# A change to a kernel

A Trainium2 kernel in raw Bass. Each change is traced through the code before it is run; then its result is given, and at the end why.

## The inputs

From the reference program:

~~~python
D_MODEL = 1024
BATCH = 1
SEQ = 256
DEPTH = 2
GRID_W = 64
CTX_LEN = 256
EPS = 1e-6
A_WIDTH = 512
A_GROUPS = 4
A_GROUP_DIM = A_WIDTH // A_GROUPS
A_CHUNK = 128
B_HEADS = 8
B_Q_LORA = 384
B_KV_LORA = 256
B_NOPE = 64
B_ROPE = 32
B_VDIM = 64
B_BLOCK = 128
ROPE_BASE = 10000.0
ROPE_FREQS = B_ROPE // 4
MLA_SCALE = (B_NOPE + B_ROPE) ** -0.5
C_HEADS = 8
C_HEAD = 64
C_WIDTH = C_HEADS * C_HEAD
C_DECAY_LORA = 64
C_AAA_LORA = 64
C_GATE_LORA = 128
C_N_DIR = 2
C_GN_EPS = 64e-5
DECAY_SCALE = 0.6065306597126334
B_COLS = B_Q_LORA + B_KV_LORA + B_ROPE
C_COLS = 3 * C_WIDTH + C_N_DIR * C_DECAY_LORA + C_N_DIR * C_AAA_LORA + C_GATE_LORA
A_COLS = 2 * A_WIDTH
G_COLS = 3 * D_MODEL
IN_COLS = B_COLS + C_COLS + A_COLS + G_COLS
Q_SL = slice(0, B_Q_LORA)
KV_SL = slice(B_Q_LORA, B_Q_LORA + B_KV_LORA)
KR_SL = slice(B_Q_LORA + B_KV_LORA, B_COLS)
C_SL = slice(B_COLS, B_COLS + C_COLS)
A_SL = slice(B_COLS + C_COLS, B_COLS + C_COLS + A_COLS)
N_EXPERTS = 16
TOP_K = 2
~~~

The reference program's inputs, by name, type and shape:

~~~text
x: float32 [1, 256, 1024]
c: float32 [1, 1024]
ctx: float32 [1, 256, 1024]
c_ctx: float32 [1024]
mod_w: float32 [2, 1024, 6144]
mod_b: float32 [2, 6144]
norm1_g: float32 [2, 1024]
norm2_g: float32 [2, 1024]
w_in: float32 [2, 1024, 6688]
a_v_gain: float32 [2, 512]
a_ws: float32 [2, 4, 128, 128]
a_bs: float32 [2, 4, 128]
b_q_norm: float32 [2, 384]
b_w_uq: float32 [2, 384, 768]
b_kv_norm: float32 [2, 256]
b_w_ukv: float32 [2, 256, 1024]
c_mu: float32 [2, 1920]
c_w0: float32 [2, 2, 512]
c_w2: float32 [2, 2, 64, 512]
c_a0: float32 [2, 2, 512]
c_a2: float32 [2, 2, 64, 512]
c_g2: float32 [2, 128, 512]
c_k_k: float32 [2, 512]
c_k_a: float32 [2, 512]
c_r_k: float32 [2, 8, 64]
c_gn_g: float32 [2, 512]
c_gn_b: float32 [2, 512]
w_up_a: float32 [2, 512, 1024]
w_up_b: float32 [2, 512, 1024]
w_up_c: float32 [2, 512, 1024]
w_o: float32 [2, 1024, 1024]
router_w: float32 [1024, 16]
router_b: float32 [16]
moe_w1: float32 [2, 16, 1024, 512]
moe_w3: float32 [2, 16, 1024, 512]
moe_w2: float32 [2, 16, 512, 1024]
final_g: float32 [1024]
~~~

## The kernel

This version passes the check below. Parts that the changes do not touch are left out, as marked.

~~~python
from contextlib import ExitStack
import numpy as np
import concourse.bass as bass
from concourse import mybir
F32 = mybir.dt.float32
ACT = mybir.ActivationFunctionType
ALU = mybir.AluOpType
AX = mybir.AxisListType
P = 128
DEPTH = 2
D = 1024
KT = D // P
CTX = 256
LAT = 256
TOK = CTX + LAT
NT = TOK // P
# ... lines 17 to 21 left out
NOPE, ROPE, VD = 64, 32, 64
QK = NOPE + ROPE
QL, KVL = 384, 256
MLA_SCALE = float((NOPE + ROPE) ** -0.5)
CW = 512
CH = 64
STEPS = TOK // CH
HS = 4
HU = 2
# ... lines 31 to 42 stand in the diff
    d, t = row // CH, row % CH
    same = d[:, None] == d[None, :]
    fwd = d[:, None] == 0
    before = np.where(fwd, t[:, None] < t[None, :], t[:, None] > t[None, :]) & same
    equal = np.eye(P, dtype=bool)
# ... lines 48 to 53 stand in the diff
    c[C_NDT] = -(before & block).astype(np.float32)
    c[C_ND] = c[C_NDT].T
    c[C_NO] = -(before & ~block).astype(np.float32).T
    for dd in range(2):
        for half in range(2):
            for i in range(CH):
                c[C_S00 + 2 * dd + half, dd * CH + i, half * CH + i] = 1.0
# ... lines 61 to 70 left out
def rope_tables():
    nf = ROPE // 4
    tok = np.arange(LAT)
    pos = np.stack([tok // 64, tok % 64], 0).astype(np.float32)
    inv = np.power(np.float32(10000.0), -np.arange(nf, dtype=np.float32) / nf)
    out = np.zeros((P, 2, LAT), np.float32)
    for ax in range(2):
        ang = pos[ax][None, :] * inv[:, None]
        for half in range(2):
            r = ax * 2 * nf + half * nf
            out[64 + r:64 + r + nf, 0] = np.cos(ang)
            out[96 + r:96 + r + nf, 1] = np.sin(ang) * (-1.0 if half == 0 else 1.0)
    return out
SHARED = {
# ... lines 85 to 103 stand in the diff
class Signals:
    def __init__(self, ctx, nc, known):
        self.ctx, self.nc, self.known = ctx, nc, known
        self.sems, self.count, self.at = {}, {}, {}
    def sem(self, name):
        name = SEMAPHORE.get(name, name)
        if name not in self.sems:
            self.sems[name] = self.ctx.enter_context(self.nc.semaphore(name))
            self.count[name] = 0
        return self.sems[name]
    def out(self, name, *key, by=1):
        s = self.sem(name)
# ... lines 116 to 119 left out
    def skip(self, name, n):
        self.sem(name)
        self.count[name] += n
    def got(self, name, *key):
        value = self.known[(name, *key)] if self.known is not None else 1
        return self.sem(name), value
# ... lines 126 to 149 left out
def build(nc, w, out, known):
    with ExitStack() as ctx:
        def sb(name, shape):
            return ctx.enter_context(nc.sbuf_tensor(name, shape, F32))
        sg = Signals(ctx, nc, known)
        OUT, GOT = sg.out, sg.got
# ... lines 156 to 159 left out
        con = sb("con", [P, NCONST, P])
        small = sb("small", [P, 150])
        vec = sb("vec", [P, NVEC])
        rep = sb("rep", [P, 4, CW])
        lora = sb("lora", [P, 3, CW])
        misc = sb("misc", [P, 2, CW])
        bias2 = misc[0:2, :, :]
        cs = misc[:, 0, :].rearrange("p (a t) -> p a t", a=2)
        bs = sb("bs", [P, 4, P])
        ws = sb("ws", [P, 4, P])
        rw = sb("rw", [P, KT, NE])
        rb = sb("rb", [P, NE])
        cc = sb("cc", [P, KT, 2])
        ca = sb("ca", [P, KT, 2])
        mod = sb("mod", [P, 48, 2])
        gain = sb("gain", [P, 2, KT, 2])
        mu2 = sb("mu2", [P, 2, 15])
        eps = sb("eps", [P, 2])
# ... lines 178 to 184 stand in the diff
        def view(at, *dims):
            n = int(np.prod(dims))
            a = arena[:, at:at + n]
            if len(dims) == 2:
# ... lines 189 to 231 left out
        at = view(4096, 4, 512)
        vsq = view(6144, 512)
        mg = view(0, KT, 512)
        sgm = view(4096, 2, 3, 512)
# ... lines 236 to 245 stand in the diff
            return CTX if l == DEPTH - 1 else 0
        def chunk_start(c, d):
            n = CTX // CH
# ... lines 249 to 251 left out
        def in_turn(make):
            flows = [make(s) for s in range(2)]
            done = False
            while not done:
                for f in flows:
# ... lines 257 to 264 stand in the diff
            sp.dma_start(x[:, :, :], w["x"]).then_inc(*OUT("x_in", by=16))
            for dst, name in ((con[:, :, :], "con"), (small[:, :], "small"), (cs[64:P, :, :], "cs"), (rw[:, :, :], "rw"),
                              (rb[:, :], "rb"), (cc[:, :, :], "cc")):
# ... lines 268 to 299 stand in the diff
        @block.tensor
        def _(pe):
            def weights(*key):
                pe.wait_ge(*GOT(f"slot{slot_of[key]}", *key))
                return ring[:, slot_of[key], :]
# ... lines 305 to 311 stand in the diff
                mm.then_inc(*OUT("norm_summed", l, which))
            def full(dst, wt, rhs, n, t0):
                for k in range(n):
                    mm = pe.matmul(dst, wt[:, k * P:(k + 1) * P], rhs[:, k, t0:TOK], start=(k == 0), stop=(k == n - 1))
                return mm
# ... lines 317 to 323 stand in the diff
                    for q in range(4):
                        wt = weights("mod", l, 4 * n + q)
                        for i in range(2):
# ... lines 327 to 329 left out
                        mm.then_inc(*OUT("chunk_used", "mod", l, 4 * n + q))
                for j in range(48):
                    if j % 4 == 0:
                        pe.wait_ge(*GOT("mod_row", l, j // 4))
# ... lines 334 to 339 stand in the diff
                    wt = weights("zc", l, i)
                    if i >= 2:
                        pe.wait_ge(*GOT("raw_copied", l, i - 2))
                    full(ps[:, i % 2, :], wt, h, KT, 0).then_inc(*OUT("chunk_used", "zc", l, i))
                for f in range(4):
# ... lines 345 to 347 left out
                    pe.matmul(ps[:, 2 + f % 2, :], C(C_BONE), kks[:, f % 2, :], start=True, stop=True) \
                        .then_inc(*OUT("kk_summed", l, f))
# ... lines 350 to 598 left out
            def gmlp(l):
# ... lines 600 to 602 left out
                for i in range(4):
                    wt = weights("zu", l, i)
                    if i >= 2:
                        pe.wait_ge(*GOT("u_gelu", l, i - 2))
                    full(ps[:, 4 + i % 2, t0:TOK], wt, h, KT, t0).then_inc(*OUT("chunk_used", "zu", l, i))
# ... lines 608 to 614 left out
                pe.wait_ge(*GOT("v_normed", l, NT - 1))
                pe.wait_ge(*GOT("u_gelu", l, 3))
                for g in range(4):
# ... lines 618 to 620 left out
                    mm.then_inc(*OUT("mixed", l, g))
            def merge(l):
                t0 = t0_of(l)
                pe.wait_ge(*GOT("ya_done", l, 3))
                pe.wait_ge(*GOT("v_normed", l, NT - 1))
                for j in range(KT):
                    for g in range(3):
                        wt = weights("gate", l, j, g)
                        if j:
                            pe.wait_ge(*GOT("gated", l, j - 1, g))
                        full(ps[:, g, t0:TOK], wt, h, KT, t0).then_inc(*OUT("chunk_used", "gate", l, j, g))
                    for g in range(3):
# ... lines 633 to 635 left out
                        if j:
                            pe.wait_ge(*GOT("merged", l, j - 1, 4))
                        for k in range(4):
                            mm = pe.matmul(ps[:, 3 + g, t0:TOK], wt[:, at_ + k * P:at_ + (k + 1) * P], y[:, 4 * g + k, t0:TOK],
                                           start=(k == 0), stop=(k == 3))
                        if g:
                            mm.then_inc(*OUT("chunk_used", "up", l, j, g // 2))
                pe.wait_ge(*GOT("merged", l, KT - 1, 4))
# ... lines 644 to 650 stand in the diff
                pe.wait_ge(*GOT("h_done", l, 1))
                for t in range(t0 // P, NT):
                    for k in range(KT):
# ... lines 654 to 693 stand in the diff
                rwkv_inputs(l)
                in_turn(lambda s: rwkv_flow(l, s))
                rwkv_readout(l)
                attention_inputs(l)
# ... lines 698 to 705 left out
        def _(act):
            def A_(o, i, f, **kw):
                return act.activation(o, i, f, **kw)
            def norm(l, which):
# ... lines 710 to 720 stand in the diff
                act.wait_ge(*GOT("norm_summed", l, which))
                act.wait_ge(*GOT("eps_set"))
                A_(rt[:, t0:], ps[:, 7, t0:], ACT.Sqrt, bias=eps[:, 0:1], scale=1.0 / D).then_inc(*OUT("norm_rooted", l, which))
                if l == DEPTH:
                    return
                for k in range(KT):
                    act.wait_ge(*GOT("x_scaled", l, which, k))
                    for s in range(t0 // CTX, 2):
                        v = h[:, k, s * CTX:(s + 1) * CTX]
                        ins = A_(v, v, ACT.Identity, scale=gain[:, which, k, s:s + 1],
                                bias=mod[:, 24 * which + k, s:s + 1])
                        ins.then_inc(*(OUT("h_done", l, which) if k == KT - 1 and s == 1 else OUT("h_part", l, which, k, s)))
            def copy(o, i):
                return A_(o, i, ACT.Copy)
            def rwkv_inputs(l):
# ... lines 736 to 743 left out
                for f in range(4):
                    act.wait_ge(*GOT("kk_clamped", l, f))
                    A_(kks[:, f % 2, :], kks[:, f % 2, :], ACT.Sqrt).then_inc(*OUT("kk_rooted", l, f))
# ... lines 747 to 751 left out
            def rwkv_step(l, c, s):
# ... lines 753 to 769 left out
                for q in range(2):
                    A_(t.tok[q], ps[:, C_, q * 256:(q + 1) * 256], ACT.Tanh, scale=0.5).then_inc(*OUT("tanhed", *k, q))
# ... lines 772 to 777 left out
                A_(t.tok[4], ps[:, D_, 0:256], ACT.Exp, scale=DECAY).then_inc(*OUT("exps", *k, 0))
                A_(t.tok[3], ps[:, D_, 256:512], ACT.Exp, scale=-DECAY).then_inc(*OUT("exps", *k, 1))
                A_(t.tok[2], ps[:, D_, 0:256], ACT.Exp, scale=-DECAY).then_inc(*OUT("exps", *k, 2))
                A_(t.end, ps[:, C_, 0:HS], ACT.Exp, scale=-DECAY).then_inc(*OUT("exps", *k, 3))
# ... lines 782 to 838 left out
            def attention_inputs(l):
# ... lines 840 to 851 left out
                for hh in range(HEADS):
                    act.wait_ge(*(GOT("q_made", l, hh) if hh % 2 == 0 else GOT("chunk_used", "uq", l, hh // 2)))
                    copy(qt[0:64, hh, t0:], ps[0:64, 4 + hh % 2, t0:]).then_inc(*OUT("q_kept", l, hh))
                for hh in range(HEADS):
                    act.wait_ge(*(GOT("k_made", l, hh) if hh < HEADS - 1 else GOT("chunk_used", "uk", l, 0)))
                    copy(kt_[0:64, hh, :], ps[0:64, 6 + hh % 2, :]).then_inc(*OUT("k_kept", l, hh))
                for i in range(NT):
                    act.wait_ge(*(GOT("v_made", l, i) if i < NT - 1 else GOT("chunk_used", "uv", l, 0)))
                    copy(vt[:, i, :], ps[:, i, :]).then_inc(*OUT("v_stored", l, i))
            def attention(l):
                pairs = attention_pairs(l)
                def probabilities(n):
# ... lines 864 to 870 left out
                    for q in range(2):
                        A_(pr[:, n % 2, q, 0:nk * P], ps[:, n % 2 * 2 + q, 0:nk * P], ACT.Exp, scale=MLA_SCALE,
                          bias=st[:, 32 + n % 2 * 8 + q:33 + n % 2 * 8 + q],
                          accum_out=st[:, 34 + n % 2 * 8 + q:35 + n % 2 * 8 + q]).then_inc(*OUT("prob", l, n, q))
                def keep(n):
# ... lines 876 to 884 left out
                    copy(y[r, 4 + hh // 2, s * CTX:(s + 1) * CTX], ps[r, 6 + n % 2, 0:256]).then_inc(*OUT("yb_kept", l, n))
# ... lines 886 to 890 left out
            def gmlp(l):
                t0 = t0_of(l)
                for i in range(4):
                    act.wait_ge(*GOT("chunk_used", "zu", l, i))
                    A_(ut[:, i, t0:], ps[:, 4 + i % 2, t0:], ACT.Gelu_apprx_tanh).then_inc(*OUT("u_gelu", l, i))
                act.wait_ge(*GOT("chunk_used", "zv", l, 3))
                for t in range(t0 // P, NT):
                    A_(vg[:, t, :], ps[:, t, :], ACT.Gelu_apprx_tanh).then_inc(*OUT("v_gelu", l, t))
                for t in range(t0 // P, NT):
                    act.wait_ge(*GOT("v_gelu", l, t))
                    if t > t0 // P:
                        act.wait_ge(*GOT("v_sq", l, t - 1))
                    A_(vsq, vg[:, t, :], ACT.Square, accum_out=st[:, 48 + t:49 + t]).then_inc(*OUT("v_sq", l, t))
                act.wait_ge(*GOT("v_sq", l, NT - 1))
                A_(st[:, 52 + t0 // P:56], st[:, 48 + t0 // P:52], ACT.Sqrt, bias=eps[:, 0:1], scale=1.0 / CW) \
                    .then_inc(*OUT("v_rooted", l))
            def merge(l):
                t0 = t0_of(l)
                for j in range(KT):
                    for g in range(3):
                        act.wait_ge(*GOT("chunk_used", "gate", l, j, g))
                        if j >= 2:
                            act.wait_ge(*GOT("merged", l, j - 2, 4))
                        elif j == 0 and g == 0:
                            act.wait_ge(*GOT("ya_done", l, 3))
# ... lines 916 to 941 stand in the diff
            act.wait_ge(*GOT("const_in"))
            A_(ca[:, :, :], cc[:, :, :], ACT.Silu).then_inc(*OUT("cond_ready"))
            for l in range(DEPTH):
# ... lines 945 to 957 left out
        def _(dve):
# ... lines 959 to 962 left out
            def norm(l, which):
                t0 = 0 if l < DEPTH and which == 0 else CTX if l == DEPTH else t0_of(l)
                V.wait_ge(*GOT("norm_rooted", l, which))
                V.reciprocal(rt[:, t0:], rt[:, t0:]).then_inc(*OUT("norm_rs", l, which))
                V.wait_ge(*GOT("norm_rs", l, which))
                for k in range(KT):
                    if l == DEPTH:
                        V.scalar_tensor_tensor(out=h[:, k, 0:LAT], in0=x[:, k, CTX:], scalar=vec[:, V_FG + k:V_FG + k + 1],
                                               in1=rt[:, t0:], op0=ALU.mult, op1=ALU.mult).then_inc(*OUT("out_ready"))
                    else:
                        TT(h[:, k, t0:], x[:, k, t0:], rt[:, t0:], ALU.mult).then_inc(*OUT("x_scaled", l, which, k))
            def modulation(l):
# ... lines 975 to 981 stand in the diff
                for q, (m, g) in enumerate(((8, V_N1), (32, V_N2))):
                    V.scalar_tensor_tensor(out=gain[:, q, :, :], in0=mod[:, m:m + 8, :], scalar=1.0,
                                           in1=vec[:, g:g + 8].unsqueeze(2).to_broadcast([P, 8, 2]),
                                           op0=ALU.add, op1=ALU.mult).then_inc(*OUT("mod_step", l, q))
                mu = vec[:, V_MU:V_MU + 15]
                V.tensor_scalar(mu2[:, 0, :], mu, 0.5, None, ALU.mult).then_inc(*OUT("mod_step", l, 2))
                V.tensor_scalar(mu2[:, 1, :], mu, -1.0, 1.0, ALU.mult, ALU.add).then_inc(*OUT("mod_ready", l))
            def rwkv_inputs(l):
                V.wait_ge(*GOT("x_scaled", l, 0, KT - 1))
                V.memset(view(MB, 1032), 0.0).then_inc(*OUT("raw_clear", l))
                V.memset(rt[:, :], 0.0).then_inc(*OUT("lora_clear", l))
# ... lines 993 to 995 left out
                for i in range(15):
# ... lines 997 to 1000 left out
                    TT(s_, r[:, :, 0:256], r[:, :, 2:258], ALU.add).then_inc(*OUT("z_sides", l, i))
# ... lines 1002 to 1011 left out
                for f in range(4):
# ... lines 1013 to 1016 left out
                    V.wait_ge(*GOT("kk_summed", l, f))
# ... lines 1018 to 1131 left out
                    V.tensor_reduce(st[:, 8:16], heads(ps[:, 0, :]), AX.X, ALU.add).then_inc(*OUT("ro", l, i, 0))
                    V.tensor_copy(st[:, 24:32], ps[:, 1, 0:8]).then_inc(*OUT("ro", l, i, 1))
                    V.wait_ge(*GOT("ro", l, i, 1))
                    V.tensor_scalar(st[:, 8:16], st[:, 8:16], 1.0 / HD, None, ALU.mult).then_inc(*OUT("ro", l, i, 2))
# ... lines 1136 to 1141 left out
                    V.tensor_reduce(st[:, 16:24], heads(tok[:, 2, :]), AX.X, ALU.add).then_inc(*OUT("var_done", l, i))
# ... lines 1143 to 1151 left out
            def attention_inputs(l):
# ... lines 1153 to 1174 left out
                for hh in range(HEADS):
                    V.wait_ge(*(GOT("q_made", l, hh) if hh % 2 == 0 else GOT("chunk_used", "uq", l, hh // 2)))
                    V.wait_ge(*(GOT("kr_made", l) if hh == 0 else GOT("q_roped", l, hh - 1)))
                    if t0 == 0:
                        V.tensor_copy(qt[64:96, hh, 0:CTX], ps[64:96, 4 + hh % 2, 0:CTX]).then_inc(*OUT("q_mid", l, hh))
                    rope(ps[:, 4 + hh % 2, :], qt[64:96, hh, CTX:], "q", l, hh).then_inc(*OUT("q_roped", l, hh))
            def attention(l):
# ... lines 1182 to 1192 left out
                for n in range(len(pairs)):
# ... lines 1194 to 1198 left out
                    V.reciprocal(st[:, c0 + 2:c0 + 4], st[:, c0 + 2:c0 + 4]).then_inc(*OUT("sum_inv", l, n))
# ... lines 1200 to 1204 left out
            def gmlp(l):
                t0 = t0_of(l)
                V.wait_ge(*GOT("v_rooted", l))
                s_ = st[:, 52 + t0 // P:56]
                V.reciprocal(s_, s_).then_inc(*OUT("v_inv", l))
                V.wait_ge(*GOT("v_inv", l))
                for t in range(t0 // P, NT):
                    V.tensor_scalar(vg[:, t, :], vg[:, t, :], st[:, 52 + t:53 + t], None, ALU.mult) \
                        .then_inc(*OUT("v_normed", l, t))
                for g in range(4):
                    V.wait_ge(*GOT("mixed", l, g))
                    o = at[:, g, t0:].rearrange("p (t i) -> p t i", i=P)
                    n = NT - t0 // P
                    V.scalar_tensor_tensor(out=o, in0=ps[:, 4 + g, t0:].rearrange("p (t i) -> p t i", i=P),
                                           scalar=vec[:, V_AVG + g:V_AVG + g + 1],
                                           in1=bs[:, g:g + 1, :].to_broadcast([P, n, P]), op0=ALU.mult, op1=ALU.add) \
                        .then_inc(*OUT("mix_biased", l, g))
                    V.wait_ge(*GOT("mix_biased", l, g))
                    TT(y[:, g, t0:], at[:, g, t0:], ut[:, g, t0:], ALU.mult).then_inc(*OUT("ya_done", l, g))
            def merge(l):
                t0 = t0_of(l)
                for j in range(KT):
                    V.wait_ge(*GOT("chunk_used", "up", l, j, 1))
                    V.wait_ge(*GOT("gated", l, j, 2))
                    o = mg[:, j, t0:]
                    for g in range(3):
                        s_ = sgm[:, j % 2, g, t0:]
                        TT(s_ if g else o, ps[:, 3 + g, t0:], s_, ALU.mult).then_inc(*OUT("merged", l, j, g))
                    for g in (1, 2):
                        V.wait_ge(*GOT("merged", l, j, g + 1))
                        TT(o, o, sgm[:, j % 2, g, t0:], ALU.add).then_inc(*OUT("merged", l, j, 2 + g))
                for j in range(KT):
                    V.wait_ge(*GOT("chunk_used", "wo", l, j))
                    for s in range(t0 // CTX, 2):
# ... lines 1239 to 1245 stand in the diff
                G = n * NG
                def grp(t):
                    return t[:, a:, :].rearrange("p t (g e) -> p (t g) e", e=EPG)
                rank = small[:, 2 + P + NE:2 + P + NE + EPG]
                dec = rank.unsqueeze(1).to_broadcast([P, G, EPG])
                m = rt[:, 0:16 * 8].rearrange("p (m g) -> p m g", g=16)
                step = [0]
                def run(ins):
                    step[0] += 1
                    ins.then_inc(*OUT("route", l, step[0]))
                    V.wait_ge(*GOT("route", l, step[0]))
                def over(i, e=EPG):
                    return m[:, i, 0:G].unsqueeze(2).to_broadcast([P, G, e])
# ... lines 1259 to 1264 left out
                V.wait_ge(*GOT("scored", l))
# ... lines 1266 to 1268 left out
                top(grp(pick), 1, grp(second))
                run(TT(m[:, 2, 0:G], m[:, 0, 0:G], m[:, 1, 0:G], ALU.add))
                def rows(i):
                    return m[:, i, 0:G].rearrange("p (t g) -> p t g", g=NG)
                dg = rank.unsqueeze(1).to_broadcast([P, n, NG])
                def wide(i):
                    return m[:, i, 0:n].unsqueeze(2).to_broadcast([P, n, NG])
                run(V.tensor_reduce(m[:, 3, 0:n], rows(2), AX.X, ALU.max))
                run(TT(rows(4), rows(2), wide(3), ALU.is_equal))
                run(TT(rows(4), rows(4), dg, ALU.mult))
# ... lines 1279 to 1319 stand in the diff
            for l in range(DEPTH):
                modulation(l)
                norm(l, 0)
# ... lines 1323 to 1334 left out
        def _(pool):
# ... lines 1336 to 1339 left out
            def run(ins, *key):
                ins.then_inc(*OUT(*key))
                last.append(key)
# ... lines 1343 to 1473 left out
~~~

## The check

Each version is built for the chip and then run in the instruction-level simulator with its race detector on. The run must end, and the outputs must be finite and agree with the reference within bounds. A version can fail by a data race, a semaphore race, a deadlock, NaN or inf, wrong values, a read of memory that it has not written, or a refusal by the build. The simulator fills memory that was never written with NaN and refuses most reads of bytes that still belong to an earlier tile.

## Change 1, to the kernel above

~~~diff
--- before.py
+++ after.py
@@ -31,12 +31,13 @@
 NE, NG, EPG, DE = 16, 4, 4, 512
 RING = 4
 SLOT = 1024
-XL = KT + NE * KT
+CAP = P
+FAR = 4096.0
 V_N1, V_N2, V_MODB, V_QN, V_KVN, V_AVG, V_MU, V_KK, V_FG = 0, 8, 16, 64, 67, 69, 73, 88, 92
 NVEC = 100
 ZR, ZK, ZV, ZKK, ZW, ZA, ZG = 0, 4, 8, 12, 16, 17, 18
-(C_ID, C_ONE, C_BONE, C_NDT, C_MS, C_MI, C_ND, C_NO, C_S00, C_S01, C_S10, C_S11) = range(12)
-NCONST = 12
+(C_ID, C_ONE, C_BONE, C_NDT, C_MS, C_MI, C_ND, C_NO, C_S00, C_S01, C_S10, C_S11, C_TRI, C_IOTA) = range(14)
+NCONST = 14
 def constants():
     c = np.zeros((NCONST, P, P), np.float32)
     row = np.arange(P)
@@ -48,6 +49,8 @@
     block = (t[:, None] // 16) == (t[None, :] // 16)
     c[C_ID] = equal
     c[C_ONE] = 1.0
+    c[C_TRI] = row[:, None] < row[None, :]
+    c[C_IOTA] = row[None, :]
     c[C_BONE] = same
     c[C_MS] = before
     c[C_MI] = before | equal
@@ -85,19 +88,19 @@
     "products_of_inverse": "p_nt2 p_n2 p_nt3 p_n4 p_nt4 p_x4 p_n8 p_x8 p_h p_ht p_x p_ht2 p_ht3 p_tt",
     "products_of_chain": "p_r p_u p_s p_o turned gram tokens_turned logits cums",
     "products_of_attention": "q_made k_made v_made scores prob_turned attended zb_summed",
-    "products_of_rest": "norm_summed kk_summed read yc_turned mixed routed comb_turned mod_turned",
+    "products_of_rest": "norm_summed kk_summed read yc_turned mixed routed mod_turned row_turned placed",
     "inverse_kept_by_act": "n2_kept n4_kept nt4_kept n8_kept h_kept x_kept ht2_kept tt_kept ar_kept bg_in",
     "chain_kept_by_act": "r_kept u_kept o_kept exps tanhed lora_in",
     "attention_by_act": "zb_kept zb_squared zb_rooted q_kept k_kept v_stored prob pt_kept yb_kept",
     "inputs_by_act": "squared norm_rooted h_done h_part raw_copied kk_rooted cond_ready zg_done mod_row",
     "readout_by_act": "var_rooted yc_kept",
-    "gmlp_by_act": "u_gelu v_gelu v_sq v_rooted scored gated",
+    "gmlp_by_act": "u_gelu v_gelu v_sq v_rooted scored gated row_kept",
     "inverse_by_dve": "nt2_kept x2_done x4_done xt_done ht_kept w_done masked bg_kept",
     "chain_by_dve": "sig_done kka kd_half kd_done bonus_a bonus_b bonus_kept operand state_sum state_new v_kept",
     "attention_by_dve": "zb_inv zb_scaled rope_sin rope_cos kr_ctx q_mid kr_made kr_spread q_roped max_raw max_done sum_inv prob_scaled",
     "inputs_by_dve": "norm_rs x_scaled mod_sum mod_step mod_ready raw_clear lora_clear state_clear z_sides z_half z_mixed kk_raw "
                      "kk_squared kk_clamped kk_inv kk_done blocks_clear eps_half eps_set out_ready",
-    "readout_by_dve": "ro var_done yc_done v_inv v_normed mix_biased ya_done merged route comb_done",
+    "readout_by_dve": "ro var_done yc_done v_inv v_normed mix_biased ya_done merged route mask_done",
     "step_by_pool": "staged ar_in x1_done x1b_done w1_done w2_done",
 }
 SEMAPHORE = {n: g for g, names in SHARED.items() for n in names.split()}
@@ -178,7 +181,7 @@
         st = sb("st", [P, 64])
         rt = sb("rt", [P, 512])
         arena = sb("arena", [P, 24640])
-        cmb = sb("cmb", [NE, TOK])
+        passes = ctx.enter_context(nc.sbuf_tensor("passes", [P, 1], mybir.dt.int32))
         ps = ctx.enter_context(nc.psum_tensor("ps", [P, 8, 512], F32))
         def C(i):
             return con[:, i, :]
@@ -236,10 +239,21 @@
         mt = view(7168, 512)
         w13 = view(0, 2, KT, 1024)
         w2 = view(16384, 2, 4, 1024)
-        he = y[:, 0:8, :].rearrange("p (u f) t -> p u f t", u=2)
-        sil = y[:, 8:10, :]
-        cb = y[:, 10:12, :]
-        cmask = rt
+        hb = h[:, :, :].rearrange("p k t -> p (k t)")
+        htok = y[:, 0:8, :].rearrange("p (n a) t -> p n (a t)", a=2)
+        xg = [hb[:, u * 1024:(u + 1) * 1024] for u in range(2)]
+        pk = [hb[:, 2048 + u * 512:2560 + u * 512].rearrange("p (n s) -> p n s", s=CAP) for u in range(2)]
+        back = [hb[:, 3072 + u * 512:3584 + u * 512] for u in range(2)]
+        het = [y[:, 8 + u, :] for u in range(2)]
+        he = [y[:, 10 + u, :] for u in range(2)]
+        ye = [rep[:, 2 * u:2 * u + 2, :] for u in range(2)]
+        pkw = lora[:, 0, :].rearrange("p (n s) -> p n s", s=CAP)
+        sil = [lora[:, 1 + u, :] for u in range(2)]
+        slots = bs[:, 0, :]
+        wsf = ws[:, :, :].rearrange("p g i -> p (g i)")
+        score, sel, pick, first, second, comb, mask, place = \
+            (wsf[:, 64 * i:64 * i + 64].rearrange("p (t e) -> p t e", e=NE) for i in range(8))
+        x_final = {}
         loads = [q for l in range(DEPTH) for q in stream(l, w)]
         slot_of = {key: i % RING for i, (key, _, _) in enumerate(loads)}
         def t0_of(l):
@@ -257,8 +271,6 @@
                     done = next(f, True) is True
         def attention_pairs(l):
             return [(s, hh) for s in (range(2) if l < DEPTH - 1 else range(1, 2)) for hh in range(HEADS)]
-        score, sel, pick, first, second, comb = \
-            (y[:, 4, 64 * i:64 * i + 64].rearrange("p (t e) -> p t e", e=NE) for i in range(6))
         block = ctx.enter_context(nc.Block())
         @block.sync
         def _(sp):
@@ -268,32 +280,35 @@
                 sp.dma_start(dst, w[name]).then_inc(*OUT("const_in", by=16))
             n = 0
             for l in range(DEPTH):
-                if l:
-                    sp.wait_ge(*GOT("h_done", l - 1, 1))
-                for dst, name in ((vec[:, :], "vec"), (rep[:, :, :], "rep"), (lora[:, :, :], "lora"),
-                                  (bias2[:, :, :], "bias2"), (bs[:, :, :], "bs"), (ws[:, :, :], "ws")):
-                    sp.dma_start(dst, w[name][l]).then_inc(*OUT("param_in", l, by=16))
                 while n < len(loads) and loads[n][0][1] == l:
                     key, src, size = loads[n]
                     if n >= RING:
                         sp.wait_ge(*GOT("chunk_used", *loads[n - RING][0]))
                     sp.dma_start(ring[:, n % RING, 0:size], src).then_inc(*OUT(f"slot{n % RING}", *key, by=16))
                     n += 1
-                sp.wait_ge(*GOT("x_added", l, KT - 1))
+                    if key == ("mod", l, 5):
+                        if l:
+                            sp.wait_ge(sg.sem(f"x_added{l - 1}"), x_final[l - 1, "sp"])
+                        for dst, name in ((vec[:, :], "vec"), (rep[:, :, :], "rep"), (lora[:, :, :], "lora"),
+                                          (bias2[:, :, :], "bias2"), (bs[:, :, :], "bs"), (ws[:, :, :], "ws")):
+                            sp.dma_start(dst, w[name][l]).then_inc(*OUT("param_in", l, by=16))
+                sp.wait_ge(*GOT(f"x_added{l}", KT - 1))
                 sp.wait_ge(*GOT("norm_summed", l, 1))
-                for u in range(2):
-                    sp.dma_start(w13[:, u, :, :], w["w13"][l, u]).then_inc(*OUT(f"w13_in{u}", l, by=16))
-                    sp.dma_start(w2[:, u, :, :], w["w2"][l, u]).then_inc(*OUT(f"w2_in{u}", l, by=16))
-                later13 = w["w13"][l].rearrange("(i u) p k n -> i u p k n", u=2)[1:]
-                later2 = w["w2"][l].rearrange("(i u) p k n -> i u p k n", u=2)[1:]
-                with sp.Fori(0, NE // 2 - 1, 1) as i:
+                sp.wait_ge(*GOT("passes_set", l))
+                passes_sp = sp.value_load(passes[0:1, 0:1], min_val=1, max_val=TOK // CAP)
+                x_final[l, "sp"] = passes_sp * (NE * KT) + KT
+                pairs13 = w["w13"][l].rearrange("(i u) p k n -> i u p k n", u=2)
+                pairs2 = w["w2"][l].rearrange("(i u) p k n -> i u p k n", u=2)
+                with sp.Fori(0, passes_sp, 1) as p:
+                    sp.wait_ge(sg.sem(f"x_added{l}"), p * (NE * KT) + KT)
                     for u in range(2):
-                        sp.wait_ge(sg.sem("y_done"), i * 16 + (l * NE * 8 + 8 * u + 8))
-                        sp.dma_start(w13[:, u, :, :], later13[i, u]).then_inc(sg.sem(f"w13_in{u}"), 16)
-                        sp.dma_start(w2[:, u, :, :], later2[i, u]).then_inc(sg.sem(f"w2_in{u}"), 16)
-                for u in range(2):
-                    sg.skip(f"w13_in{u}", 16 * (NE // 2 - 1))
-                    sg.skip(f"w2_in{u}", 16 * (NE // 2 - 1))
+                        sp.dma_start(w13[:, u, :, :], pairs13[0, u]).then_inc(sg.sem(f"w13_in{u}{l}"), 16)
+                        sp.dma_start(w2[:, u, :, :], pairs2[0, u]).then_inc(sg.sem(f"w2_in{u}{l}"), 16)
+                    with sp.Fori(0, NE // 2 - 1, 1) as i:
+                        for u in range(2):
+                            sp.wait_ge(sg.sem(f"y_done{l}"), p * NE + i * 2 + (u + 1))
+                            sp.dma_start(w13[:, u, :, :], pairs13[1:][i, u]).then_inc(sg.sem(f"w13_in{u}{l}"), 16)
+                            sp.dma_start(w2[:, u, :, :], pairs2[1:][i, u]).then_inc(sg.sem(f"w2_in{u}{l}"), 16)
             sp.wait_ge(*GOT("out_ready",))
             sp.dma_start(out, h[:, :, 0:LAT]).then_inc(*OUT("out_stored", by=16))
             sp.wait_ge(*GOT("out_stored"))
@@ -305,7 +320,7 @@
             def norm(l, which):
                 t0 = 0 if l < DEPTH and which == 0 else CTX if l == DEPTH else t0_of(l)
                 if which == 1:
-                    pe.wait_ge(*GOT("x_added", l, KT - 1))
+                    pe.wait_ge(*GOT(f"x_added{l}", KT - 1))
                 for k in range(KT):
                     pe.wait_ge(*GOT("squared", l, which, k))
                     mm = pe.matmul(ps[:, 7, t0:], C(C_ONE), sq[:, k, t0:], start=(k == 0), stop=(k == KT - 1))
@@ -317,7 +332,6 @@
             def modulation(l):
                 pe.wait_ge(*GOT("cond_ready"))
                 pe.wait_ge(*GOT("const_in"))
-                pe.wait_ge(*GOT("param_in", l))
                 for n in range(12):
                     if n >= 2:
                         pe.wait_ge(*GOT("mod_row", l, n - 2))
@@ -334,6 +348,7 @@
                     mm = pe.transpose(ps[:, 0, 2 * j:2 * j + 2], y[0:2, j // 4, j % 4 * P:(j % 4 + 1) * P], con[0:2, C_ID, 0:2])
                 mm.then_inc(*OUT("mod_turned", l))
             def rwkv_inputs(l):
+                pe.wait_ge(*GOT("param_in", l))
                 pe.wait_ge(*GOT("h_done", l, 0))
                 pe.wait_ge(*GOT("mod_ready", l))
                 for i in range(15):
@@ -644,7 +659,7 @@
                 for j in range(KT):
                     wt = weights("wo", l, j)
                     if j >= 2:
-                        pe.wait_ge(*GOT("x_added", l, j - 2))
+                        pe.wait_ge(*GOT(f"x_added{l}", j - 2))
                     full(ps[:, 6 + j % 2, t0:TOK], wt, mg, KT, t0).then_inc(*OUT("chunk_used", "wo", l, j))
             def router(l):
                 t0 = t0_of(l)
@@ -654,40 +669,79 @@
                         mm = pe.matmul(ps[:, 6, t * NE:(t + 1) * NE], h[:, k, t * P:(t + 1) * P], rw[:, k, :],
                                        start=(k == 0), stop=(k == KT - 1))
                 mm.then_inc(*OUT("routed", l))
-                pe.wait_ge(*GOT("comb_done", l))
                 for t in range(t0 // P, NT):
-                    mm = pe.transpose(ps[0:NE, 7, t * P:(t + 1) * P], comb[:, t, :], C(C_ID))
-                mm.then_inc(*OUT("comb_turned", l))
+                    if t >= t0 // P + 2:
+                        pe.wait_ge(*GOT("row_kept", l, t - 2))
+                    for f in range(KT):
+                        b = t % 2 * 2 + f // 4
+                        mm = pe.transpose(ps[:, b, f % 4 * P:(f % 4 + 1) * P], h[:, f, t * P:(t + 1) * P], C(C_ID))
+                    mm.then_inc(*OUT("row_turned", l, t))
+                pe.wait_ge(*GOT("mask_done", l))
+                a = t0 // P
+                for t in range(a, NT):
+                    for i in range(a, t + 1):
+                        pe.matmul(ps[:, 6, 64 + t * NE:64 + (t + 1) * NE], C(C_ONE if i < t else C_TRI), mask[:, i, :],
+                                  start=(i == a), stop=(i == t))
+                for i in range(a, NT):
+                    mm = pe.matmul(ps[:, 6, 128:128 + NE], C(C_ONE), mask[:, i, :], start=(i == a), stop=(i == NT - 1))
+                mm.then_inc(*OUT("placed", l))
             def experts(l):
                 t0 = t0_of(l)
-                nf = l * NE * 4
-                nd = l * NE * 8
-                ne = l * NE
-                pe.wait_ge(*GOT("comb_spread", l, "first"))
-                with pe.Fori(0, NE, 2) as e:
-                    for u in range(2):
-                        pe.wait_ge(sg.sem(f"w13_in{u}"), e * 8 + 16 * (l * (NE // 2) + 1))
-                        for f in range(4):
-                            if f == 1:
-                                pe.wait_ge(sg.sem("comb_masked"), e + (ne + u + 1))
-                                pe.wait_ge(sg.sem("comb_spread"), e + (ne + u + l + 1))
-                                pe.matmul(ps[:, 7, t0:TOK], con[0:NE, C_ONE, :], cmask[0:NE, t0:TOK], start=True,
-                                          stop=True).then_inc(sg.sem("comb_rowed"), 1)
-                            pe.wait_ge(sg.sem("he_gated"), e * 4 + (nf + 4 * (l + 1) + 4 * u + f - 1))
+                tiles = range(t0 // P, NT)
+                def S(name):
+                    return sg.sem(f"{name}{l}")
+                pe.wait_ge(*GOT("passes_set", l))
+                pe.wait_ge(*GOT("row_kept", l, NT - 1))
+                n_passes = pe.value_load(passes[0:1, 0:1], min_val=1, max_val=TOK // CAP)
+                with pe.Fori(0, n_passes, 1) as p:
+                    with pe.Fori(0, NE // 2, 1) as j:
+                        n = pe.snap(p * NE + j * 2)
+                        for u in range(2):
+                            pe.wait_ge(S("picks"), n + (u + 1))
+                            pe.wait_ge(S("xg_kept"), n + u)
+                            for f in range(KT):
+                                for t in tiles:
+                                    mm = pe.matmul(ps[:, f // 4, f % 4 * P:(f % 4 + 1) * P], htok[:, t, f * P:(f + 1) * P],
+                                                   pk[u][:, t, :], start=(t == tiles[0]), stop=(t == NT - 1))
+                            mm.then_inc(S("gathered"), 1)
+                            pe.wait_ge(S("weighted"), n + (u + 1))
+                            pe.wait_ge(S("back_kept"), n + u)
+                            for t in tiles:
+                                mm = pe.transpose(ps[:, 7, t * P:(t + 1) * P], pkw[:, t, :], C(C_ID))
+                            mm.then_inc(S("turned_back"), 1)
+                        for u in range(2):
+                            pe.wait_ge(S("xg_kept"), n + (u + 1))
+                            pe.wait_ge(S(f"w13_in{u}"), p * (8 * NE) + j * 16 + 16)
+                            pe.wait_ge(S("he_done"), n + u)
+                            pe.wait_ge(S("ye_kept"), n)
                             for q in range(2):
                                 for k in range(KT):
-                                    mm = pe.matmul(ps[:, 2 * q + f % 2, t0:TOK],
-                                                   w13[:, u, k, q * 512 + f * P:q * 512 + (f + 1) * P], h[:, k, t0:TOK],
-                                                   start=(k == 0), stop=(k == KT - 1))
-                            mm.then_inc(sg.sem("h13_done"), 1)
-                        pe.wait_ge(sg.sem(f"w2_in{u}"), e * 8 + 16 * (l * (NE // 2) + 1))
-                        pe.wait_ge(sg.sem("he_done"), e * 4 + (nf + 4 * u + 4))
-                        for d in range(KT):
-                            pe.wait_ge(sg.sem("x_added"), e * 8 + (XL * l + 8 * u + 7 + d))
+                                    mm = pe.matmul(ps[:, 3 + q, :], xg[u][:, k * P:(k + 1) * P],
+                                                   w13[:, u, k, q * 512:(q + 1) * 512], start=(k == 0), stop=(k == KT - 1))
+                            mm.then_inc(S("h13_done"), 1)
+                        for u in range(2):
+                            pe.wait_ge(S("he_done"), n + (u + 1))
+                            pe.wait_ge(S("het_kept"), n + u)
                             for k in range(4):
-                                mm = pe.matmul(ps[:, 4 + d % 2, t0:TOK], w2[:, u, k, d * P:(d + 1) * P], he[:, u, k, t0:TOK],
-                                               start=(k == 0), stop=(k == 3))
-                            mm.then_inc(sg.sem("y_done"), 1)
+                                mm = pe.transpose(ps[:, 2, k * P:(k + 1) * P], he[u][:, k * P:(k + 1) * P], C(C_ID))
+                            mm.then_inc(S("he_turned"), 1)
+                            pe.wait_ge(S("het_kept"), n + (u + 1))
+                            pe.wait_ge(S(f"w2_in{u}"), p * (8 * NE) + j * 16 + 16)
+                            if u == 0:
+                                pe.wait_ge(S("x_added"), n * KT + KT)
+                            for q in range(2):
+                                for k in range(4):
+                                    mm = pe.matmul(ps[:, (5, 3)[u] + q, :], het[u][:, k * P:(k + 1) * P],
+                                                   w2[:, u, k, q * 512:(q + 1) * 512], start=(k == 0), stop=(k == 3))
+                            mm.then_inc(S("y_done"), 1)
+                        for u in range(2):
+                            pe.wait_ge(S("ye_kept"), n + (u + 1))
+                            pe.wait_ge(S("back_kept"), n + (u + 1))
+                            for d in range(KT):
+                                if u or d >= 2:
+                                    pe.wait_ge(S("x_added"), n * KT + (KT + KT * u + d - 1))
+                                pe.matmul(ps[:, 5 + d % 2, t0:TOK], ye[u][:, d // 4, d % 4 * P:(d % 4 + 1) * P],
+                                          back[u][:, t0:TOK], start=True, stop=True).then_inc(S("scattered"), 1)
             for l in range(DEPTH):
                 modulation(l)
                 norm(l, 0)
@@ -710,11 +764,11 @@
                 t0 = 0 if l < DEPTH and which == 0 else CTX if l == DEPTH else t0_of(l)
                 for k in range(KT):
                     if which == 1:
-                        act.wait_ge(*GOT("x_added", l, k))
+                        act.wait_ge(*GOT(f"x_added{l}", k))
                         if k == 0:
                             act.wait_ge(*GOT("chunk_used", "wo", l, KT - 1))
                     elif l:
-                        act.wait_ge(sg.sem("x_added"), XL * l)
+                        act.wait_ge(sg.sem(f"x_added{l - 1}"), x_final[l - 1, "act"])
                     else:
                         act.wait_ge(*GOT("x_in"))
                     A_(sq[:, k, t0:], x[:, k, t0:], ACT.Square).then_inc(*OUT("squared", l, which, k))
@@ -916,26 +970,39 @@
                         A_(sgm[:, j % 2, g, t0:], ps[:, g, t0:], ACT.Sigmoid).then_inc(*OUT("gated", l, j, g))
             def experts(l):
                 t0 = t0_of(l)
+                def S(name):
+                    return sg.sem(f"{name}{l}")
                 act.wait_ge(*GOT("routed", l))
                 A_(score[:, t0 // P:, :], ps[:, 6, t0 // P * NE:NT * NE].rearrange("p (t e) -> p t e", e=NE), ACT.Sigmoid) \
                     .then_inc(*OUT("scored", l))
-                act.wait_ge(*GOT("comb_turned", l))
-                copy(cmb[0:NE, t0:], ps[0:NE, 7, t0:]).then_inc(*OUT("comb_spread", l, "first"))
-                sg.skip("comb_spread", NE)
-                nf, ne = l * NE * 4, l * NE
-                with act.Fori(0, NE, 2) as e:
-                    for u in range(2):
-                        for f in range(4):
-                            if f == 1:
-                                act.wait_ge(sg.sem("comb_rowed"), e + (ne + u + 1))
-                                act.wait_ge(sg.sem("he_gated"), e * 4 + (nf + 4 * (l + 1) + 4 * u - 3))
-                                copy(cb[:, u, t0:], ps[:, 7, t0:]).then_inc(sg.sem("comb_spread"), 1)
-                            act.wait_ge(sg.sem("h13_done"), e * 4 + (nf + 4 * u + f + 1))
-                            act.wait_ge(sg.sem("he_gated"), e * 4 + (nf + 4 * (l + 1) + 4 * u + f - 1))
-                            A_(sil[:, f % 2, t0:], ps[:, f % 2, t0:], ACT.Silu).then_inc(sg.sem("silu_done"), 1)
+                for t in range(t0 // P, NT):
+                    act.wait_ge(*GOT("row_turned", l, t))
+                    b = t % 2 * 2
+                    copy(htok[:, t, :].rearrange("p (b k) -> p b k", b=2), ps[:, b:b + 2, :]).then_inc(*OUT("row_kept", l, t))
+                act.wait_ge(*GOT("passes_set", l))
+                n_passes = act.value_load(passes[0:1, 0:1], min_val=1, max_val=TOK // CAP)
+                x_final[l, "act"] = n_passes * (NE * KT) + KT
+                with act.Fori(0, n_passes, 1) as p:
+                    with act.Fori(0, NE // 2, 1) as j:
+                        n = act.snap(p * NE + j * 2)
+                        act.wait_ge(S("scattered"), n * KT)
+                        for u in range(2):
+                            act.wait_ge(S("gathered"), n + (u + 1))
+                            copy(xg[u].rearrange("p (b k) -> p b k", b=2), ps[:, 0:2, :]).then_inc(S("xg_kept"), 1)
+                            act.wait_ge(S("turned_back"), n + (u + 1))
+                            copy(back[u][:, t0:], ps[:, 7, t0:]).then_inc(S("back_kept"), 1)
+                        for u in range(2):
+                            act.wait_ge(S("h13_done"), n + (u + 1))
+                            A_(sil[u], ps[:, 3, :], ACT.Silu).then_inc(S("silu_done"), 1)
+                        for u in range(2):
+                            act.wait_ge(S("he_turned"), n + (u + 1))
+                            copy(het[u], ps[:, 2, :]).then_inc(S("het_kept"), 1)
+                            act.wait_ge(S("y_done"), n + (u + 1))
+                            b = (5, 3)[u]
+                            copy(ye[u], ps[:, b:b + 2, :]).then_inc(S("ye_kept"), 1)
             def modulation(l):
                 if l:
-                    act.wait_ge(sg.sem("x_added"), XL * l)
+                    act.wait_ge(sg.sem(f"x_added{l - 1}"), x_final[l - 1, "act"])
                 for n in range(12):
                     act.wait_ge(*GOT("chunk_used", "mod", l, 4 * n + 3))
                     copy(y[0:2, n, :], ps[0:2, 1 + n % 2, :]).then_inc(*OUT("mod_row", l, n))
@@ -975,7 +1042,7 @@
                 V.wait_ge(*GOT("param_in", l))
                 V.wait_ge(*GOT("mod_turned", l))
                 if l:
-                    V.wait_ge(sg.sem("x_added"), XL * l)
+                    V.wait_ge(sg.sem(f"x_added{l - 1}"), x_final[l - 1, "dve"])
                 TT(mod[:, :, :], ps[:, 0, 0:96].rearrange("p (j s) -> p j s", s=2),
                    vec[:, V_MODB:V_MODB + 48].unsqueeze(2).to_broadcast([P, 48, 2]), ALU.add).then_inc(*OUT("mod_sum", l))
                 V.wait_ge(*GOT("mod_sum", l))
@@ -1239,7 +1306,7 @@
                         r = slice(s * CTX, (s + 1) * CTX)
                         ins = V.scalar_tensor_tensor(out=x[:, j, r], in0=ps[:, 6 + j % 2, r], scalar=mod[:, 16 + j, s:s + 1],
                                                      in1=x[:, j, r], op0=ALU.mult, op1=ALU.add)
-                    ins.then_inc(*OUT("x_added", l, j))
+                    ins.then_inc(*OUT(f"x_added{l}", j))
             def router(l):
                 a = t0_of(l) // P
                 n = NT - a
@@ -1279,41 +1346,61 @@
                 run(V.tensor_reduce(m[:, 3, 0:n], rows(4), AX.X, ALU.max))
                 run(TT(rows(4), rows(4), wide(3), ALU.is_equal))
                 run(TT(grp(first), grp(first), grp(second), ALU.add))
-                run(TT(grp(first), grp(first), over(4), ALU.mult))
-                run(TT(first[:, a:, :], first[:, a:, :], score[:, a:, :], ALU.mult))
+                TT(grp(mask), grp(first), over(4), ALU.mult).then_inc(*OUT("mask_done", l))
+                V.wait_ge(*GOT("mask_done", l))
+                run(TT(first[:, a:, :], mask[:, a:, :], score[:, a:, :], ALU.mult))
                 run(V.tensor_reduce(m[:, 5, 0:n], first[:, a:, :], AX.X, ALU.add))
                 run(V.reciprocal(m[:, 5, 0:n], m[:, 5, 0:n]))
-                TT(comb[:, a:, :], first[:, a:, :], m[:, 5, 0:n].unsqueeze(2).to_broadcast([P, n, NE]), ALU.mult) \
-                    .then_inc(*OUT("comb_done", l))
+                run(TT(comb[:, a:, :], first[:, a:, :], m[:, 5, 0:n].unsqueeze(2).to_broadcast([P, n, NE]), ALU.mult))
+                V.wait_ge(*GOT("placed", l))
+                pos = ps[:, 6, 64 + a * NE:64 + NT * NE].rearrange("p (t e) -> p t e", e=NE)
+                run(V.scalar_tensor_tensor(out=place[:, a:, :], in0=pos, scalar=-FAR, in1=mask[:, a:, :], op0=ALU.add, op1=ALU.mult))
+                run(V.tensor_scalar(place[:, a:, :], place[:, a:, :], FAR, None, ALU.add))
+                run(V.tensor_reduce(m[:, 6, 0:1], ps[:, 6, 128:128 + NE], AX.X, ALU.max))
+                run(V.tensor_scalar(m[:, 6, 1:2], m[:, 6, 0:1], float(CAP), 1.0, ALU.is_gt, ALU.add))
+                for i in range(2, TOK // CAP):
+                    run(V.tensor_scalar(m[:, 6, 2:3], m[:, 6, 0:1], float(i * CAP), None, ALU.is_gt))
+                    run(TT(m[:, 6, 1:2], m[:, 6, 1:2], m[:, 6, 2:3], ALU.add))
+                run(V.tensor_copy(slots, C(C_IOTA)))
+                V.tensor_copy(passes[:, :], m[:, 6, 1:2]).then_inc(*OUT("passes_set", l))
             def experts(l):
                 t0 = t0_of(l)
-                nf, nd, ne = l * NE * 4, l * NE * 8, l * NE
-                V.wait_ge(*GOT("comb_spread", l, "first"))
-                for i in range(4):
-                    V.memset(st[:, 60:61], 0.0).then_inc(sg.sem("he_gated"), 1)
-                    V.wait_ge(sg.sem("he_gated"), nf + 4 * l + i + 1)
-                with V.Fori(0, NE, 2) as e:
-                    for u in range(2):
-                        V.wait_ge(sg.sem("comb_rowed"), e + (ne + u))
-                        V.tensor_scalar(cmask[0:NE, t0:], cmb[:, t0:], small[0:NE, bass.ds(e + (2 + P + u), 1)], None, ALU.mult) \
-                            .then_inc(sg.sem("comb_masked"), 1)
-                        for f in range(4):
-                            V.wait_ge(sg.sem("silu_done"), e * 4 + (nf + 4 * u + f + 1))
-                            TT(he[:, u, f, t0:], ps[:, 2 + f % 2, t0:], sil[:, f % 2, t0:], ALU.mult) \
-                                .then_inc(sg.sem("he_gated"), 1)
-                            V.wait_ge(sg.sem("he_gated"), e * 4 + (nf + 4 * (l + 1) + 4 * u + f + 1))
-                            V.wait_ge(sg.sem("comb_spread"), e + (ne + u + l + 2))
-                            TT(he[:, u, f, t0:], he[:, u, f, t0:], cb[:, u, t0:], ALU.mult).then_inc(sg.sem("he_done"), 1)
-                        for d in range(KT):
-                            V.wait_ge(sg.sem("y_done"), e * 8 + (nd + 8 * u + d + 1))
-                            V.wait_ge(sg.sem("x_added"), e * 8 + (XL * l + 8 * u + d + 1))
-                            for s in range(t0 // CTX, 2):
-                                r = slice(s * CTX, (s + 1) * CTX)
-                                ins = V.scalar_tensor_tensor(out=x[:, d, r], in0=ps[:, 4 + d % 2, r],
-                                                             scalar=mod[:, 40 + d, s:s + 1], in1=x[:, d, r],
-                                                             op0=ALU.mult, op1=ALU.add)
-                            ins.then_inc(sg.sem("x_added"), 1)
-                sg.skip("x_added", NE * KT)
+                a = t0 // P
+                nt = NT - a
+                def S(name):
+                    return sg.sem(f"{name}{l}")
+                V.wait_ge(*GOT("passes_set", l))
+                V.wait_ge(*GOT("row_turned", l, NT - 1))
+                n_passes = V.value_load(passes[0:1, 0:1], min_val=1, max_val=TOK // CAP)
+                x_final[l, "dve"] = n_passes * (NE * KT) + KT
+                sl = slots.unsqueeze(1).to_broadcast([P, nt, CAP])
+                with V.Fori(0, n_passes, 1) as p:
+                    with V.Fori(0, NE // 2, 1) as j:
+                        n = V.snap(p * NE + j * 2)
+                        for u in range(2):
+                            def of_expert(t):
+                                e = wsf[:, (5 if t == "comb" else 7) * 64 + a * NE:][:, 0:nt * NE]
+                                return e.rearrange("p (t e) -> p t e", e=NE)[:, :, bass.ds(j * 2 + u, 1)].to_broadcast([P, nt, CAP])
+                            V.wait_ge(S("slots_moved"), p)
+                            TT(pk[u][:, a:, :], sl, of_expert("place"), ALU.is_equal).then_inc(S("picks"), 1)
+                            V.wait_ge(S("picks"), n + (u + 1))
+                            V.wait_ge(S("turned_back"), n + u)
+                            TT(pkw[:, a:, :], pk[u][:, a:, :], of_expert("comb"), ALU.mult).then_inc(S("weighted"), 1)
+                        for u in range(2):
+                            V.wait_ge(S("silu_done"), n + (u + 1))
+                            TT(he[u], ps[:, 4, :], sil[u], ALU.mult).then_inc(S("he_done"), 1)
+                        for u in range(2):
+                            for d in range(KT):
+                                V.wait_ge(S("scattered"), n * KT + (KT * u + d + 1))
+                                V.wait_ge(S("x_added"), n * KT + (KT * u + d + 1))
+                                for s in range(t0 // CTX, 2):
+                                    r = slice(s * CTX, (s + 1) * CTX)
+                                    ins = V.scalar_tensor_tensor(out=x[:, d, r], in0=ps[:, 5 + d % 2, r],
+                                                                 scalar=mod[:, 40 + d, s:s + 1], in1=x[:, d, r],
+                                                                 op0=ALU.mult, op1=ALU.add)
+                                ins.then_inc(S("x_added"), 1)
+                    V.wait_ge(S("weighted"), p * NE + NE)
+                    V.tensor_scalar(slots, slots, float(CAP), None, ALU.add).then_inc(S("slots_moved"), 1)
             V.memset(eps[:, 0:1], EPS).then_inc(*OUT("eps_half"))
             V.memset(eps[:, 1:2], GN_EPS).then_inc(*OUT("eps_set"))
             V.wait_ge(*GOT("const_in"))
~~~

### Trace

1. The diff, hunk by hunk.
 - Constants: `XL` goes; CAP=128, FAR, C_TRI and C_IOTA come in, NCONST=14.
 - `SHARED`: `row_turned`, `placed`, `row_kept` and `mask_done` replace the comb names.
 - Buffers: `cmb` becomes `passes` [128,1] int32. New views lie over `h` (xg, pk, back), `y` (htok, het, he), `rep` (ye), `lora` (pkw, sil), `bs` (slots) and `ws` (score to place).
 - SP: parameter loads move behind `("mod", l, 5)`; expert loads get a loop over `passes_sp`.
 - PE: `param_in` wait moves to `rwkv_inputs`; router transposes h through banks 0-3 and counts in bank 6; experts are rewritten over banks 0-7.
 - ACT: copies and Silu for the new experts; waits use `x_final`.
 - DVE: place and pass count, then picks, weights, gating, accumulation into x, and `slots` moved once per pass.

2. Sizes of the views. h is 8*512=4096 floats: xg takes 0-2047, pk 2048-3071, back 3072-4095. y has 12 rows: htok 0-7, het 8-9, he 10-11. wsf holds 8*64=512. ye uses 2 of rep's 4 rows per u. Everything fits, and nothing overlaps inside a set.

3. Is h overwritten while it is still needed? DVE writes pk after `V.wait_ge(*GOT("row_turned", l, NT - 1))`, the last transpose of h, which follows `routed`. ACT writes xg after `gathered`, which is later. Closed.

4. Router values. C_TRI is row<col, so its matmul gives the count of earlier tokens in the tile, and C_ONE adds the earlier tiles. `(pos - 4096) * mask + 4096` leaves pos for chosen tokens and 4096 for the rest, above any slot up to 511; these integers are exact in fp32. Passes = 1 + (max>128) + (max>256) + (max>384), from 1 to 4. The bank 6 groups for t run one after another in separate columns; ACT's read of columns 0-63 precedes `mask_done` through `scored`. `first_mm` clears bits, not data, by the Trainium skill's PSUM page, so finished columns survive. DVE's reads of bank 6 end before `passes_set`, on which PE waits.

5. Can the expert loop lock up? p=0, j=0, n=0. DVE makes picks=1 and weighted=1; PE gathers into banks 0-1 (gathered=1) and turns back into bank 7. ACT copies, xg_kept=1 and back_kept=1. For u=1 DVE needs turned_back 1 and PE needs xg_kept 1 and back_kept 1: all met. h13 u=0 needs w13_in0 at 16, he_done 0; u=1 needs he_done 1, which DVE gives after silu_done 1. ACT's later order is het, ye, het, ye; PE's is he_turned, y, he_turned, y, each met. Scatter d=2 needs x_added 8+1, and DVE gives it after scattered 1. At j=7, n=14, the first y wait is 14*8+8=120: j=6 brought x_added to 8+112=120. The next pass starts at p*128+8=136. The waits close with no cycle.

6. Bank sharing in that loop. Banks 3-4: h13 for the next u waits he_done n+u, and u=1's y product waits he_done n+2 before writing them; the next j waits ye_kept n. Banks 5-6: y for u=0 waits all earlier x_added; the scatter waits ye_kept n+2. At u=1, d=0 the wait is n*8+15, covering d=6 of u=0, the last user of bank 5. Bank 2 waits het_kept, bank 7 back_kept. No two engines meet in a bank.

7. Weight slots. The first pair loads at x_added p*128+8; for p=0 merge and `norm_summed` are over. Pair i+1 waits y_done p*16+2i+u+1, which follows the h13 and w2 reads of slot u. PE expects p*128+16j+16, equal to 8 loads of 16 per pass. Each buffer has its own semaphore, so no count mixes two DMAs.

8. Next, the moved parameter loads, at l=1. SP loads mod chunks 0 to 5; chunk 5 needs chunk_used of mod chunk 1, which PE gives without any parameter. Then `sp.wait_ge(sg.sem(f"x_added{l - 1}"), x_final[l - 1, "sp"])`, value passes*128+8, and then DMAs into vec, rep, lora, bias2, `bs[:, :, :]` and ws. This wait does not depend on parameters, so no cycle forms. PE's parameter use now waits in `rwkv_inputs`, DVE's in `modulation`.

9. Does the x_added total cover every layer-0 use of those buffers? rep (ye): the last scatter read precedes the last x_added. lora: sil was read before he_done, pkw before turned_back. ws: comb and place were read before the `weighted` increment that PE waited on. vec: no expert use. mod is not a DMA target.

10. bs is left: `slots = bs[:, 0, :]`. Reads by the picks precede `picks`. After the j loop, though, each pass ends with `V.wait_ge(S("weighted"), p * NE + NE)` and `V.tensor_scalar(slots, slots, float(CAP), None, ALU.add).then_inc(S("slots_moved"), 1)`. It stands after the last `ins.then_inc(S("x_added"), 1)` in DVE's stream, and it runs in the final pass too. With one pass: x_added0 reaches 136 at j=7, u=1, d=7; only then does DVE issue the read and write of `slots`. SP is released at that same 136.

11. Could another edge hold SP back? The only wait on `slots_moved` is DVE's own, at the top of a further pass. At l=1 SP's other waits before the bs DMA are chunk_used for mod chunks 0 and 1 and for earlier chunks; they come from PE, which at that point in modulation waits on `cond_ready`, `const_in` and slot loads, and none of these follow the slots update. DVE's wait on `param_in` orders the DMA before later DVE work, not before this op. The rep and lora DMAs issued before it do not wait on DVE. So DVE's read and write of bs[:, 0, :] and SP's DMA write of the same 512 bytes per partition are unordered. The first loop `if l:` is met at l=1 with DEPTH=2, so it occurs in every run. In the worse order, layer 1's bias would also gain 128.

12. Remaining places. `passes` is rewritten in layer 1 long after every engine's load, each of which precedes work that DVE waited for. y in the next modulation is written by ACT after its own x_added total. New per-layer semaphores number about 40; the total over all names cannot be formed from the print.

13. Forecast: the protocol of the expert loop holds, and no earlier certain fault appears in layer 0. The unordered pair on bs between DVE's last `slots` update and SP's layer-1 parameter DMA exists on every schedule, so a race detector should report a data race on SBUF there.

Verdict before the run: it fails with a data race (chance of passing: 6 in 100).

### Result

The version failed with a data race.

~~~text
RaceCondition: Single-core race (core 0)
WRITE(bs) without proper synchronization with prior op WRITE(bs) which is DVE instruction #1255, but this WRITE is only synchronized with DVE instructions through #1254. The current op is SDMA packets on HWDGE queue of SP (qSPDynamicHW) engines 0,1,2,3,4,5,6,7,8,9,10,11,12,13,14,15 (#186 on engine 0).
Prior Instruction I-15697 : DVE TensorScalarPtr wait:S[weighted0]>=R[DVE_tmp_15694] out=[dt.float32@bs_set:[[512, 128], [1, 128]]] in=[dt.float32@bs_set:[[512, 128], [1, 128]], 128] op0=AluOpType.add reverse0=False op1=AluOpType.bypass reverse1=False apply_transpose=False is_tensor_scalar_addr=False is_scalar_tensor_tensor=False is_tensor_tensor_scan=False negate_second_output=False  update:S[slots_moved0]++1
Current Instruction I-415 :  SP DMACopy out=[dt.float32@bs_set:[[512, 128], [1, 512]]] in=[dt.float32@in_bs_set+65536:[[512, 128], [1, 512]]] queue=qSPDynamicHW mode=Copy oob_is_err=True cce_op=AluOpType.bypass single_packet=False ant_dge_precooked=True  update:S[param_in]+=16
~~~

## Trying a fix

Steps 10 and 11 found this: DVE #1255 is the closing `slots` add, which updates `slots_moved0`; SP's bs DMA is ordered only through #1254 by `x_added0`. SP must also wait until `slots_moved0` equals the pass count, which includes the final pass.

~~~diff
--- before.py
+++ after.py
@@ -290,4 +290,5 @@
                         if l:
                             sp.wait_ge(sg.sem(f"x_added{l - 1}"), x_final[l - 1, "sp"])
+                            sp.wait_ge(sg.sem(f"slots_moved{l - 1}"), x_final[l - 1, "moved"])
                         for dst, name in ((vec[:, :], "vec"), (rep[:, :, :], "rep"), (lora[:, :, :], "lora"),
                                           (bias2[:, :, :], "bias2"), (bs[:, :, :], "bs"), (ws[:, :, :], "ws")):
@@ -298,4 +299,5 @@
                 passes_sp = sp.value_load(passes[0:1, 0:1], min_val=1, max_val=TOK // CAP)
                 x_final[l, "sp"] = passes_sp * (NE * KT) + KT
+                x_final[l, "moved"] = passes_sp
                 pairs13 = w["w13"][l].rearrange("(i u) p k n -> i u p k n", u=2)
                 pairs2 = w["w2"][l].rearrange("(i u) p k n -> i u p k n", u=2)
~~~

DVE increments `slots_moved0` once per pass, so its final value is `passes_sp`, and waiting for it orders every `slots` update before the bs DMA. DVE needs no layer-1 parameter to get there, so no deadlock arises. No semaphore is added. The remaining risk is a layer-1 fault that the early stop hid, or trouble with keeping the loaded register value alive across the loops; `x_final` already relies on the same value. Chance of passing: 82 in 100.

The patched version passed the check.

The run confirms that the added wait removes the reported race and that nothing else stops the check; the patched version was not run on a chip. The patch cures the fault and keeps the whole change. It orders a little more than the fault needs: the wait stands before all six parameter DMAs, so the loads of `vec`, `rep`, `lora`, `bias2` and `ws` also follow the last `slots` update, which only `bs` needs. The printed code shows no second place to mend.

## Why change 1 failed

The deciding rule, from the message, is that two writes to the same bytes need an ordering edge. The Trainium skill's architecture overview calls unsynced concurrent access a real hazard. In the kernel before change 1 the printed lines give `bs` no compute writer.

On a chip (not run) a late update would spoil 128 columns of layer 1's `bs`. Four DMAs are issued between the wait and this one, and HWDGE has about 0.6 µs to first byte, so DVE would likely finish first. Harm is possible, not shown.

The trace in hindsight. Steps 10 and 11 decided it, and the message confirms the pair and its order.

Step 6 is false in "the scatter waits ye_kept n+2". The code has `n + (u + 1)`, so u=0 waits n+1 and only u=1 waits n+2. The bank verdict survives, since u=0's scatter uses banks 5-6, which ACT has read by n+1.

Step 8's "chunk 5 needs chunk_used of mod chunk 1" assumes the load order in `stream`, which is left out. The patched version's pass settles, in the simulator, the doubts about lock-up and semaphore counts.

To carry over. When a buffer reloaded by DMA for the next layer gains a compute writer, check that the DMA is ordered, directly or through a chain of waits, after that buffer's last read and write. An increment by an earlier instruction of the same engine does not give that order.
